# A change to a kernel

A Trainium2 kernel in raw Bass. Each change is traced through the code before it is run; then its result is given, and at the end why.

## The inputs

From the reference program:

~~~python
D_MODEL = 1024
BATCH = 1
SEQ = 512
DEPTH = 2
N_EVEN = (DEPTH + 1) // 2
N_ODD = DEPTH // 2
A_HEADS = 8
A_HEAD_DIM = 64
IDX_HEADS = 4
IDX_DIM = 64
TOPK_MAX = 256
Q_BLOCK = 128
B_HEADS = 4
B_DK = 64
B_DV = 128
GLA_RANK = 16
GLA_TAU = 16.0
GLA_CHUNK = 64
C_WIDTH = D_MODEL
CONV_WIDTH = 31
REL_BUCKETS = 32
REL_MAX_EXACT = 16
REL_MAX_DIST = 128
EPS = 1e-6
A_W = A_HEADS * A_HEAD_DIM
B_KW = B_HEADS * B_DK
B_VW = B_HEADS * B_DV
EVEN_SPLIT = [A_W, A_W, A_W, A_W,
              IDX_HEADS * IDX_DIM, IDX_DIM, IDX_HEADS,
              B_KW, B_KW, B_VW, B_VW, GLA_RANK]
EVEN_COLS = int(sum(EVEN_SPLIT))
ODD_SPLIT = [C_WIDTH, C_WIDTH, C_WIDTH]
ODD_COLS = int(sum(ODD_SPLIT))
MIX_W = A_W + B_VW
kernel_name = "hybrid_dsa_gla_conformer_block"
_drawn_inputs = setup_inputs
def setup_inputs(seed: int = 0) -> dict:
    key = jax.random.key(seed)
    ks = jax.random.split(key, 20)
    f32 = jnp.float32
    nrm = lambda k, shape, s: jax.random.normal(k, shape, f32) * s
    return {
        "x": nrm(ks[0], (BATCH, SEQ, D_MODEL), 1.0),
        "rel_bias": nrm(ks[1], (REL_BUCKETS, A_HEADS), 0.5),
        "norm_even": 1.0 + nrm(ks[2], (N_EVEN, D_MODEL), 0.02),
        "w_in_even": nrm(ks[3], (N_EVEN, D_MODEL, EVEN_COLS), D_MODEL ** -0.5),
        "w_gla_lr": nrm(ks[4], (N_EVEN, GLA_RANK, B_KW), GLA_RANK ** -0.5),
        "b_gla_lr": nrm(ks[5], (N_EVEN, B_KW), 0.1),
        "gla_norm": 1.0 + nrm(ks[6], (N_EVEN, B_DV), 0.02),
        "w_out_even": nrm(ks[7], (N_EVEN, MIX_W, D_MODEL), MIX_W ** -0.5),
        "norm_odd": 1.0 + nrm(ks[8], (N_ODD, D_MODEL), 0.02),
        "w_in_odd": nrm(ks[9], (N_ODD, D_MODEL, ODD_COLS), D_MODEL ** -0.5),
        "conv_w": nrm(ks[10], (N_ODD, CONV_WIDTH, C_WIDTH), CONV_WIDTH ** -0.5),
        "conv_b": nrm(ks[11], (N_ODD, C_WIDTH), 0.02),
        "conv_ln_g": 1.0 + nrm(ks[12], (N_ODD, C_WIDTH), 0.02),
        "conv_ln_b": nrm(ks[13], (N_ODD, C_WIDTH), 0.02),
        "w_out_odd": nrm(ks[14], (N_ODD, C_WIDTH, D_MODEL), C_WIDTH ** -0.5),
        "norm_f": 1.0 + nrm(ks[15], (D_MODEL,), 0.02),
    }
def setup_inputs(seed=0):
    import zlib
    import numpy as np
    out = dict(_drawn_inputs(seed))
    spreads = {}
    factors = {'norm_even': 2.949,
     'b_gla_lr': 2.97,
     'gla_norm': 6.568,
     'norm_odd': 6.336,
     'conv_b': 4.409,
     'conv_ln_g': 7.643,
     'conv_ln_b': 8.0,
     'norm_f': 2.864}
    for name, (base, spread) in spreads.items():
        noise = np.random.default_rng([zlib.crc32(name.encode()), seed]).standard_normal(out[name].shape)
        drawn = base * np.exp(spread * noise) if base else spread * noise
        out[name] = __import__('jax').numpy.asarray(drawn.astype(out[name].dtype))
    for name, factor in factors.items():
        out[name] = (out[name] * factor).astype(out[name].dtype)
    return out
~~~

## The kernel

This version passes the check below. Parts that the changes do not touch are left out, as marked.

~~~python
from contextlib import ExitStack
import concourse.bass as bass
from concourse import mybir
F32 = mybir.dt.float32
F32R = mybir.dt.float32r
BF16 = mybir.dt.bfloat16
I32 = mybir.dt.int32
U8 = mybir.dt.uint8
ALU = mybir.AluOpType
ACT = mybir.ActivationFunctionType
AX = mybir.AxisListType
P = 128
D = 1024
S = 512
KC = D // P
TB = S // P
HALF = S // 2
EPS = 1e-6
AH, AD = 8, 64
IH, ID = 4, 64
# ... lines 21 to 37 left out
C_QB = C_WI + IH
C_KB = C_QB + BH * DK
C_VB = C_KB + BH * DK
# ... lines 41 to 47 stand in the diff
    for d in range(S):
        if d < MAXEX:
            b = d
# ... lines 51 to 54 left out
def plan_slots():
    a = lambda m, c: ("a", (0,), [(0, m, c, 256)])
    b = lambda m, c, ks: [("b", ks[0:4], [(0, m, c, 512)]), ("b", ks[4:8], [(0, m, c, 512)])]
    up = tuple(range(KC))
    s = [("a", (0,), [(0, "e", C_QI, P), (P, "e", C_QI + P, P)]),
         ("a", (0,), [(0, "e", C_KI, ID + IH), (ID + IH, "e", C_LR, RANK)]),
         a("e", C_QB), a("e", C_KB)]
# ... lines 62 to 68 stand in the diff
    s += b("oo", 0, up) + b("oo", 512, up)
    return s
def hybrid_trunk(nc, x, rel_bias, norm_even, w_in_even, w_gla_lr, b_gla_lr, gla_norm, w_out_even,
                 norm_odd, w_in_odd, conv_w, conv_b, conv_ln_g, conv_ln_b, w_out_odd, norm_f, out):
# ... lines 73 to 81 stand in the diff
            if S_ODD <= j < S_OO:
                c0 = pieces[0][2]
                if c0 < D:
                    CHUNK[j] = c0 // P
                    evac_by += ["val", "act"]
                else:
                    GATE[j] = (c0 - 2 * D) // P
# ... lines 89 to 100 stand in the diff
        raw_full[j] = n_in[j % 2]
    ctx = ExitStack()
# ... lines 103 to 108 stand in the diff
        w_hi = [sb(f"w_hi{i}", [P, 2048], F32R) for i in range(3)]
        w_lo = [sb(f"w_lo{i}", [P, 2048], F32R) for i in range(3)]
        hT_hi = sb("hT_hi", [P, KC, S], F32R)
        hT_lo = sb("hT_lo", [P, KC, S], F32R)
        r_x = sb("r_x", [P, 4096])
        r_oa = sb("r_oa", [P, 2048])
# ... lines 115 to 124 stand in the diff
        ident_bf = sb("ident_bf", [P, P], BF16)
        ones = sb("ones", [P, P])
        level_mask = sb("level_mask", [P, 6, P], U8)
        NROW = CW + 4
        pvec = sb("pvec", [P, KC, NROW])
        pb3 = sb("pb3", [P, 4])
# ... lines 131 to 138 left out
        stat = sb("stat", [P, 16])
        half_sq = sb("half_sq", [P, 2 * TB])
# ... lines 141 to 153 left out
        x_t = r_x[:].rearrange("p (t d) -> p t d", t=TB)
# ... lines 155 to 195 left out
        prod = [r_g[:, 512 * i:512 * i + 512] for i in range(4)]
        pool_acc = [r_g[:, 2048 + 512 * i:2560 + 512 * i] for i in range(4)]
        quad_diag = [[r_vb[:, 1024 + P * (2 * i + a):1024 + P * (2 * i + a + 1)] for a in range(2)] for i in range(2)]
        u_rows = [t[:].rearrange("p (g t) -> p g t", g=4) for t in (r_att, r_ka)]
        ln_sq = [(r_qkb if c < 4 else r_va)[:, 512 * (c % 4):512 * (c % 4) + 512] for c in range(KC)]
# ... lines 201 to 206 stand in the diff
            last = bias_tab[:, h, w - 1:w]
            return bass.AP(last.tensor, last.offset, [list(last.ap[0]), [-1, w]])
        def cols_k(t, c0, c1):
            return t[:].rearrange("p (k n) -> p k n", k=KC)[:, :, c0:c1]
        def hx(tb, c):
            return (oa if c < 4 else ob)[:, tb, P * (c % 4):P * (c % 4) + P]
        bias_rows = nc.dram_tensor("bias_rows", [AH, S + P], F32, kind="Internal").ap()
        bank = [ctx.enter_context(nc.psum_tensor(f"bank{i}", [P, 512], F32)) for i in range(8)]
# ... lines 215 to 219 left out
        lr_zero = sem("lr_zero")
        raw_in = [sem(f"raw_in{i}") for i in range(2)]
# ... lines 222 to 227 stand in the diff
        pool_chain = sem("pool_chain")
        first_raw = sem("first_raw")
# ... lines 230 to 232 left out
        hi_ready = sem("hi_ready")
        lo_ready = sem("lo_ready")
        squares = sem("squares")
        half_squares = sem("half_squares")
        var_ready = sem("var_ready")
# ... lines 238 to 243 left out
        hT_in_bank = sem("hT_in_bank")
        hT_hi_ready = sem("hT_hi_ready")
        hT_ready = sem("hT_ready")
        half_used = sem("half_used")
        group_done = sem("group_done")
        act_emptied = sem("act_emptied")
        dve_emptied = sem("dve_emptied")
# ... lines 251 to 272 left out
        ob_summed = sem("ob_summed")
# ... lines 274 to 276 left out
        qk_done = sem("qk_done")
# ... lines 278 to 284 left out
        oa_emptied = sem("oa_emptied")
# ... lines 286 to 309 left out
        mixed_a = sem("mixed_a")
# ... lines 311 to 329 left out
        NSTEP = TB * AH
        ATT_S0 = S_GB
# ... lines 332 to 341 stand in the diff
            b = (4 + (FIRST[S_ODD] + c // 2) % 4) if half == 0 else c // 2
            return bank[b][:, HALF * (c % 2):HALF * (c % 2) + HALF]
# ... lines 344 to 351 stand in the diff
            return QUAD_CHUNKS.index(c) + 1
        block = ctx.enter_context(nc.Block())
        @block.sync
        def _(sp):
            x_rows = x[0].rearrange("(t p) d -> t p d", p=P)
            for t in (0, 1):
                sp.dma_start(x_t[:, t, :], x_rows[t]).then_inc(x_in[t], 16)
            sp.dma_start(even_rows[:], norm_even.rearrange("a (c p) -> (a c) p", p=P)).then_inc(even_in, 16)
            raw_0 = w_raw[0][:].rearrange("p (k n) -> p k n", k=KC)
            src_0 = WSRC["e"].rearrange("(k p) n -> p k n", p=P)[:, :, C_QI:C_QI + 2 * P]
            sp.dma_start(raw_0[:, 0:4, :], src_0[:, 0:4, :]).then_inc(first_raw, 16)
            sp.dma_start(raw_0[:, 4:KC, :], src_0[:, 4:KC, :]).then_inc(raw_in[0], 16)
            for t in (2, 3):
# ... lines 365 to 370 stand in the diff
                    if kind == "a":
                        dst = w_raw[j % 2][:].rearrange("p (k n) -> p k n", k=KC)[:, :, at:at + n]
                        src = WSRC[m].rearrange("(k p) n -> p k n", p=P)[:, :, c0:c0 + n]
# ... lines 374 to 376 left out
                    sp.dma_start(dst, src).then_inc(raw_in[j % 2], 16)
# ... lines 378 to 392 left out
            for j in range(3, NS):
                if j == 4:
                    sp.wait_ge(ki_ready, 1)
                    sp.dma_start(kiT[ID:2 * ID, :], kiT[0:ID, :]).then_inc(ki_twice, 16)
                if j == 5:
                    sp.wait_ge(rev_ready, 1)
                    sp.dma_start(bias_rows, bias_by_dist).then_inc(bias_stored, 16)
                if j in TABLE_HEADS:
                    sp.wait_ge(bias_stored, 16)
                    sp.wait_ge(normed, 2 * TB)
                    h0, h1 = TABLE_HEADS[j]
# ... lines 404 to 410 stand in the diff
                    sp.wait_ge(quad_rows_ready, 1)
                    for g in range(4):
                        for q in range(4):
                            sp.dma_start(quad_w[32 * q:32 * q + 32, g, :, :],
                                         quad_rows[32 * g:32 * g + 32, q, :, :]).then_inc(quad_w_in, 16)
                c = j - S_ODD - 4
                if c in QUAD_CHUNKS:
                    sp.wait_ge(u_ready, c + 1)
# ... lines 419 to 430 left out
            for t in range(TB):
                for half in range(2):
                    cols = slice(512 * half, 512 * half + 512)
# ... lines 434 to 437 left out
        def _(pool):
            chain = [0]
            def link(ins):
                chain[0] += 1
                ins.then_inc(pool_chain, 1)
                pool.wait_ge(pool_chain, chain[0])
# ... lines 444 to 459 left out
            def rsqrt(first, last, ready, value, done):
                pool.wait_ge(ready, value)
                nc.gpsimd.tensor_tensor(rstd[:, first:last], stat[:, first:last], minus_half[:, first:last],
                                        ALU.pow).then_inc(done, 1)
            def split_lo(j):
                pool.wait_ge(hi_ready, j)
                if j >= 3:
                    wait_slot_used(pool, j - 3)
                if j == 1:
# ... lines 469 to 475 stand in the diff
                if i == 0:
                    pool.wait_ge(hi_ready, j)
                    wait_slot_used(pool, j - 3)
                ins = nc.gpsimd.tensor_tensor(w_lo[j % 3][:, cols], w_raw[j % 2][:, cols],
                                              w_hi[j % 3][:, cols].bitcast(F32), ALU.subtract)
                if i == 3:
                    ins.then_inc(lo_ready, 1)
# ... lines 483 to 512 left out
            def diff(it):
# ... lines 514 to 518 left out
                if it == "k":
                    dv = dst.rearrange("p (b c) -> p b c", c=P)
                    bv = bsum.rearrange("p (b c) -> p b c", c=P)
                    last = bv[:, :, P - 1:P].to_broadcast([P, 8, P])
# ... lines 523 to 530 left out
            def add_products(c):
                for k in range(1, POOL_TAPS):
# ... lines 533 to 536 left out
                    nc.gpsimd.tensor_tensor(pool_acc[c % 4], pool_acc[c % 4], prod[m % 4], ALU.add).then_inc(pool_added, 1)
            def add_outputs():
                for i, (dst, a, b, c) in enumerate(((0, 0, 1, 2), (1, 2, 3, 4), (2, 4, 5, 6))):
                    pool.wait_ge(conv_done, c)
                    nc.gpsimd.tensor_tensor(prod[dst], conv_y(a), conv_y(b), ALU.add).then_inc(y_added, 1)
                    if i == 1:
                        pool.wait_ge(y_added, 2)
                        nc.gpsimd.tensor_tensor(prod[0], prod[0], prod[1], ALU.add).then_inc(y_added, 1)
# ... lines 545 to 551 stand in the diff
                    for i in range(3):
                        pool.wait_ge(lnsq_ready, 2 * i + 2)
                        nc.gpsimd.tensor_tensor(ln_sq[2 * i], ln_sq[2 * i], ln_sq[2 * i + 1],
                                                ALU.add).then_inc(lnsq_paired, 1)
# ... lines 556 to 589 left out
        def _(act):
            chain = [0]
            def link(ins):
                chain[0] += 1
# ... lines 594 to 612 stand in the diff
                    nc.scalar.activation(hT_hi[:, c, HALF * half:HALF * half + HALF], half_bank(half, c), ACT.Copy,
                                         scale=scale(c)).then_inc(hT_hi_ready, 1)
            def empty(g, dst, rows=P, scale=1.0, func=ACT.Copy):
                act.wait_ge(group_done, g + 1)
                nc.scalar.activation(dst, proj_bank(g)[0:rows, :], func, scale=scale).then_inc(act_emptied, 1)
            def row_square(t, buf):
                act.wait_ge(x_in[t], 16)
                nc.scalar.activation(buf, x_t[:, t, :], ACT.Square, accum_out=stat[:, t:t + 1]).then_inc(squares, 1)
# ... lines 621 to 642 left out
            def soft(n):
# ... lines 644 to 647 left out
                nc.scalar.activation(prob[n % 2][:, 0:w], logit[n % 2][:, 0:w], ACT.Exp, bias=neg_max[:, n:n + 1],
                                     accum_out=row_sum[:, n:n + 1]).then_inc(prob_ready, 1)
            for s_ in range(S_OE):
# ... lines 651 to 660 left out
                elif s_ == 2:
                    empty(g, qbT[:, 0:S], scale=DK ** -0.5)
                    act.wait_ge(wi_T, 1)
                    nc.scalar.activation(wi[:], bank[6][:, 0:TB * (RANK + IH)].rearrange(
                        "p (t c) -> p t c", t=TB)[:, :, 0:IH], ACT.Copy,
                        scale=ID ** -0.5 * IH ** -0.5).then_inc(wi_ready, 1)
# ... lines 667 to 693 left out
                elif S_QA <= s_ < S_VA:
                    its = ITEM_STEP.get(s_ + 1, [])
                    c = 2 * (s_ - S_QA) if s_ < S_KA else 2 * (s_ - S_KA)
                    if s_ == S_QA:
# ... lines 698 to 700 left out
                        for q in range(4):
                            rows = slice(32 * q, 32 * q + 32)
# ... lines 703 to 722 left out
                elif s_ >= ATT_S0:
# ... lines 724 to 734 left out
                    if s_ == S_GB + 1:
                        act.wait_ge(act_emptied, evacs_through(FIRST[S_GB] + 3, "act"))
                        nc.scalar.activation(r_vb[:], r_vb[:], ACT.Silu).then_inc(gates_silu, 1)
# ... lines 738 to 745 stand in the diff
                    n = TB * half + t
                    if n0 + n:
                        act.wait_ge(half_squares, n0 + n)
# ... lines 749 to 765 stand in the diff
                act.wait_ge(u_ready, c + 1)
                for k in range(POOL_TAPS):
                    tap, m = PE_TAPS + k, (POOL_TAPS - 1) * c + k - 1
                    src, w = upad[c % NPAD][:, tap:tap + S], pvec[:, c, tap:tap + 1]
# ... lines 770 to 781 left out
            for s_ in range(S_ODD, S_OO):
                split_hi(s_ + 2)
                g = FIRST[s_]
                if s_ in CHUNK:
# ... lines 786 to 790 left out
                    for a in range(N_QUADS[c]):
                        for q in range(4):
                            nc.scalar.activation(quad_diag[c % 2][a][:, 32 * q:32 * q + 32], ident_4[:], ACT.Copy,
                                                 scale=quad_w[:, q, a, c:c + 1]).then_inc(diag_ready, 1)
# ... lines 795 to 822 left out
            for c in range(KC):
# ... lines 824 to 827 left out
                else:
                    wait_slot_used(act, S_OO - 1)
# ... lines 830 to 832 left out
            for s_ in range(S_OO, NS - 2):
                split_hi(s_ + 2)
            def final_left(t):
                act.wait_ge(rstd_ready, 2 * TB + t + 1)
# ... lines 837 to 844 stand in the diff
            chain = [0]
            def link(ins):
                chain[0] += 1
                ins.then_inc(dve_chain, 1)
                dve.wait_ge(dve_chain, chain[0])
            def scale_rows(t, count):
                dve.wait_ge(rstd_ready, count)
                nc.vector.tensor_scalar(oa[:, t, :], x_t[:, t, 0:512], rstd[:, t:t + 1], None,
                                        ALU.mult).then_inc(normed, 1)
                nc.vector.tensor_scalar(ob[:, t, :], x_t[:, t, 512:], rstd[:, t:t + 1], None,
                                        ALU.mult).then_inc(normed, 1)
            def row_variance(t, n0, half):
                dve.wait_ge(half_squares, n0 + TB * half + t + 1)
                v = stat[:, t:t + 1]
                if half == 0:
                    link(nc.vector.tensor_scalar(v, half_sq[:, t:t + 1], 1.0 / D, EPS, ALU.mult, ALU.add))
# ... lines 861 to 872 stand in the diff
                    cols = slice(HALF * half, HALF * half + HALF)
                    nc.vector.scalar_tensor_tensor(
                        out=hT_lo[:, c, cols], in0=half_bank(half, c), scalar=scale(c),
                        in1=hT_hi[:, c, cols].bitcast(F32), op0=ALU.mult, op1=ALU.subtract).then_inc(hT_ready, 1)
# ... lines 877 to 910 left out
            for b in range(NB):
                lo_d, hi_d = starts[b], starts[b + 1]
                last = nc.vector.tensor_copy(bias_by_dist[:, P + lo_d:P + hi_d],
# ... lines 914 to 961 left out
            EARLY_ROUNDS = ROUNDS - 8
# ... lines 963 to 1092 left out
            dve.wait_ge(oa_emptied, TB - 1)
            nc.vector.tensor_tensor(oa[:, 0:TB - 1, :], oa[:, 0:TB - 1, :], gate_a[:, 0:TB - 1, :],
                                    ALU.mult).then_inc(mixed_a, 1)
            empty_oa(TB - 1)
            dve.wait_ge(oa_emptied, TB)
# ... lines 1098 to 1104 stand in the diff
                        g = FIRST[s0 + 2 * half] + t
                        dve.wait_ge(group_done, g + 1)
                        xs = x_t[:, t, 512 * half:512 * half + 512]
                        nc.vector.tensor_tensor(xs, proj_bank(g)[:], xs, ALU.add).then_inc(dve_emptied, 1)
# ... lines 1109 to 1111 left out
                        if half:
                            if t == 0:
                                for u in range(TB):
# ... lines 1115 to 1146 stand in the diff
                ins = nc.vector.memset(upad[i][:, 0:CW - 1], 0.0)
            link(ins)
            chunk_slots = sorted(CHUNK, key=lambda j: CHUNK[j])
            def glu(c):
                g = FIRST[chunk_slots[c]]
                dve.wait_ge(act_emptied, evacs_through(g + 1, "act"))
# ... lines 1153 to 1254 left out
                    norm_scale(c + 2)
            m_low(KC - 1)
# ... lines 1257 to 1263 stand in the diff
                dve.wait_ge(rstd_ready, 2 * TB + t + 1)
                dve.wait_ge(weighted, TB + t + 1)
                nc.vector.tensor_scalar(x_t[:, t, 512:], x_weighted[:, t, 512:], rstd[:, t:t + 1], None,
                                        ALU.mult).then_inc(y_right, 1)
            residual(S_OO, lambda t, half: row_variance(t, 2 * TB, half), final_rows, weigh)
# ... lines 1269 to 1282 stand in the diff
            def even_rows_in(t):
                half = t // 2
                if half:
                    pe.wait_ge(even_ready, 1)
                    pe.wait_ge(hT_ready, 4)
# ... lines 1288 to 1320 left out
            def slot_ready(j):
                pe.wait_ge(lo_ready, j + 1)
            def group_a(j, i, between={}, signal={}):
# ... lines 1324 to 1326 left out
                wh = w_hi[j % 3][:].rearrange("p (k n) -> p k n", k=KC)
                wl = w_lo[j % 3][:].rearrange("p (k n) -> p k n", k=KC)
                passes = ((wh, hT_hi), (wh, hT_lo), (wl, hT_hi))
                order = [(k, q) for k in range(KC) for q in range(3)]
# ... lines 1331 to 1337 left out
                        ins.then_inc(signal[n + 1], 1)
                ins.then_inc(group_done, 1)
# ... lines 1340 to 1346 stand in the diff
                wl = w_lo[j % 3][:].rearrange("p (k n) -> p k n", k=4)
                for i in range(*part):
                    k = ks[i]
                    if hT_base is not None:
                        pe.wait_ge(hT_ready, hT_base + (i if first else 4 + i) + 1)
                    for q, (h, w) in enumerate(((hT_hi, wh), (hT_hi, wl), (hT_lo, wh))):
                        ins = nc.tensor.matmul(proj_bank(g)[:], h[:, k, P * t:P * t + P], w[:, i, :],
                                               start=(first and i == 0 and q == 0), stop=(final and i == 3 and q == 2))
                if part[1] == 4:
                    if final:
                        ins.then_inc(group_done, 1)
                    elif t == TB - 1:
                        ins.then_inc(half_used, 1)
            def first_products(half, ks, q, begins=False, ends=False):
                wh = w_hi[0][:].rearrange("p (k n) -> p k n", k=KC)
                wl = w_lo[0][:].rearrange("p (k n) -> p k n", k=KC)
# ... lines 1363 to 1531 left out
            for s_ in range(3, S_OE):
# ... lines 1533 to 1544 left out
                else:
                    for t in range(TB):
                        for half in range(2):
# ... lines 1548 to 1550 left out
                            unit_b(s_, t, part=(2 * half, 2 * half + 2))
                            if n <= 0:
                                qk_pair(2 * n + 2)
                            if n >= 0:
# ... lines 1555 to 1583 stand in the diff
                    bank_free(g)
                cols = slice(HALF * half, HALF * half + HALF)
                wh = w_hi[S_ODD % 3][:].rearrange("p (k n) -> p k n", k=KC)
                wl = w_lo[S_ODD % 3][:].rearrange("p (k n) -> p k n", k=KC)
# ... lines 1588 to 1688 left out
    for i, (shape, dtype) in enumerate(_OUTS):
# ... lines 1690 to 1694 left out
~~~

## The check

Each version is built for the chip and then run in the instruction-level simulator with its race detector on. The run must end, and the outputs must be finite and agree with the reference within bounds. A version can fail by a data race, a semaphore race, a deadlock, NaN or inf, wrong values, a read of memory that it has not written, or a refusal by the build. The simulator fills memory that was never written with NaN and refuses most reads of bytes that still belong to an earlier tile.

## Change 1, to the kernel above

~~~diff
--- before.py
+++ after.py
@@ -41,7 +41,7 @@
 C_GB = C_VB + BH * DV
 C_LR = C_GB + BH * DV
 M_KI = ID + RANK + IH
-B_FIRST = (4, 5, 6, 7, 0, 1, 2, 3)
+MIX = ("late b", "late a", "s1", "s2", "s3", "early a", "s4")
 def bucket_starts():
     import math
     first = {}
@@ -62,7 +62,7 @@
     s += b("e", C_VB, up)
     s += [a("e", C_QA), a("e", C_QA + 256), a("e", C_KA), a("e", C_KA + 256)]
     s += b("e", C_VA, up) + b("e", C_GB, up) + b("e", C_GA, up)
-    s += b("oe", 0, B_FIRST) + b("oe", 512, B_FIRST)
+    s += [("s", up[4:8], [(0, "oe", 0, 512)]), ("s", up[0:4], [(0, "oe", 0, 512)])] + [("t", (), [])] * (len(MIX) - 2)
     vg = lambda c: ("a", (0,), [(0, "o", c * P, P), (P, "o", D + c * P, P)])
     gate = lambda n: a("o", 2 * D + n * 256)
     s += [vg(c) for c in range(KC)] + [gate(n) for n in range(4)]
@@ -73,9 +73,10 @@
     SLOTS = plan_slots()
     NS = len(SLOTS)
     WSRC = {"e": w_in_even[0], "oe": w_out_even[0], "o": w_in_odd[0], "oo": w_out_odd[0]}
-    S_VB, S_QA, S_KA, S_VA, S_GB, S_GA, S_OE, S_ODD, S_OO = 4, 6, 8, 10, 12, 14, 16, 20, 32
+    S_VB, S_QA, S_KA, S_VA, S_GB, S_GA, S_OE, S_ODD, S_OO = 4, 6, 8, 10, 12, 14, 16, 23, 35
     FIRST, evac_by = {}, []
     CHUNK, GATE = {}, {}
+    BEGINS = [j for j, slot in enumerate(SLOTS) if slot[0] == "b" and (j < S_OE) == (j % 2 == 0)]
     for j, (kind, ks, pieces) in enumerate(SLOTS):
         if kind == "a":
             FIRST[j] = len(evac_by)
@@ -89,12 +90,12 @@
                     evac_by += ["act", "act"]
             else:
                 evac_by += ["act"] if j == 1 else ["act", "act"]
-        elif j % 2 == 0:
+        elif j in BEGINS:
             FIRST[j] = FIRST[j + 1] = len(evac_by)
             evac_by += ["residual" if j >= S_OE else "act"] * TB
     def evacs_through(g, who):
         return sum(1 for e in evac_by[:g + 1] if e == who)
-    R_MIX, R_ODD, R_OUT = 2 * KC, 3 * KC, 5 * KC
+    R_ODD, R_OUT = 2 * KC, 4 * KC
     raw_full, n_in = {}, [0, 0]
     for j, (_, ks, pieces) in enumerate(SLOTS):
         n_in[j % 2] += 16 * len(pieces) if j else 16
@@ -103,6 +104,10 @@
     with ctx:
         def sb(name, shape, dt=F32):
             return ctx.enter_context(nc.sbuf_tensor(name, shape, dt))
+        def shared(name, shape):
+            with nc.sbuf_tensor(name, shape, F32) as plain:
+                pass
+            return plain, sb(name + "_split", shape, F32R)
         def sem(name):
             return ctx.enter_context(nc.semaphore(name))
         w_raw = [sb(f"w_raw{i}", [P, 2048]) for i in range(2)]
@@ -115,10 +120,10 @@
         r_ob = sb("r_ob", [P, 2048])
         r_qa = sb("r_qa", [P, 2048])
         r_ka = sb("r_ka", [P, 4 * (S + 4)])
-        r_va = sb("r_va", [P, 2048])
+        r_va, r_va_split = shared("r_va", [P, 2048])
         r_vb = sb("r_vb", [P, 2048])
         r_qkb = sb("r_qkb", [P, 2048])
-        r_g = sb("r_g", [P, 4096])
+        r_g, r_g_split = shared("r_g", [P, 4096])
         r_att = sb("r_att", [P, 4 * (S + 4)])
         neg_mask = sb("neg_mask", [P, 1280], BF16)
         ident = sb("ident", [P, P])
@@ -201,6 +206,12 @@
         gate_s = lambda c: (r_qa if c < 4 else r_ka)[:, 512 * (c % 4):512 * (c % 4) + 512]
         nf_row = r_att[:, 0:D]
         sq_junk = r_att[:, D:2 * D]
+        late_b = r_vb[:, 0:1024]
+        s1 = r_qkb[:, 0:1024]
+        s2, s2_lo, s2_hi = r_g[:, 1024:2048], r_g_split[:, 1024:2048], r_g_split[:, 2048:3072]
+        s3, s3_lo, s3_hi = r_g[:, 0:1024], r_g_split[:, 0:1024], r_g_split[:, 3072:4096]
+        s4, s4_lo, s4_hi = r_va[:, 0:1024], r_va_split[:, 0:1024], r_va_split[:, 1024:2048]
+        mix_junk = r_qkb[:, 1024:1536]
         AT_REL = KC * NROW + 4
         ROW_NO, ROW_CB, ROW_LG, ROW_LB = CW, CW + 1, CW + 2, CW + 3
         def bias_cols(h, w):
@@ -222,6 +233,22 @@
         bias_stored = sem("bias_stored")
         table_in = sem("table_in")
         x_again = sem("x_again")
+        b12_in = sem("b12_in")
+        b22_in = sem("b22_in")
+        t1_ready = sem("t1_ready")
+        t2_ready = sem("t2_ready")
+        t3_ready = sem("t3_ready")
+        t4_ready = sem("t4_ready")
+        mixed_T = sem("mixed_T")
+        mix_hi = sem("mix_hi")
+        mix_low = sem("mix_low")
+        late_kept = sem("late_kept")
+        s1_ready = sem("s1_ready")
+        s2_ready = sem("s2_ready")
+        s3_ready = sem("s3_ready")
+        s4_ready = sem("s4_ready")
+        mix_unit = sem("mix_unit")
+        mix_added = sem("mix_added")
         nf_in = sem("nf_in")
         out_done = sem("out_done")
         pool_const = sem("pool_const")
@@ -332,10 +359,16 @@
         def wait_slot_used(eng, j):
             if SLOTS[j][0] == "a":
                 eng.wait_ge(group_done, FIRST[j] + (1 if j == 1 else 2))
-            elif j % 2:
+            elif S_OE <= j < S_ODD:
+                eng.wait_ge(mix_unit, 2 * (j - S_OE) + 2)
+            elif j in BEGINS:
+                eng.wait_ge(half_used, BEGINS.index(j) + 1)
+            else:
                 eng.wait_ge(group_done, FIRST[j] + TB)
-            else:
-                eng.wait_ge(half_used, sum(1 for i in range(0, j + 1, 2) if SLOTS[i][0] == "b"))
+        def raw(j):
+            if S_OE + 2 <= j < S_ODD:
+                return {S_OE + 2: w_raw[0], S_OE + 3: r_qa, S_OE + 4: r_att, S_OE + 5: w_raw[1], S_OE + 6: r_ka}[j][:, 0:2048]
+            return w_raw[j % 2][:]
         def proj_bank(g):
             return bank[g % 4 + (4 if g >= FIRST[S_ODD] else 0)]
         def odd_bank(half, c):
@@ -344,8 +377,6 @@
         def even_bank(half, c):
             b = (4, 5, 6, 7)[c // 2] if half == 0 else (2, 3, 4, 5)[c // 2]
             return bank[b][:, HALF * (c % 2):HALF * (c % 2) + HALF]
-        def mixed_bank(n):
-            return (FIRST[S_OE] + n) % 4 if n < 4 else n
         m_bank = lambda c: bank[(2, 3, 0)[c % 3]]
         JOB = {S_ODD + 1 + c: c for c in range(KC)}
         def quad_no(c):
@@ -365,6 +396,8 @@
                 sp.dma_start(x_t[:, t, :], x_rows[t]).then_inc(x_in[t], 16)
             def load(j):
                 kind, ks, pieces = SLOTS[j]
+                if kind == "t":
+                    return
                 if j >= 2:
                     sp.wait_ge(lo_ready, j - 1)
                 for at, m, c0, n in pieces:
@@ -404,7 +437,14 @@
                     rows = bias_rows[h0:h1, 1:1 + S]
                     src = bass.AP(rows.tensor, rows.offset, [[1, P], [S + P, h1 - h0], [1, S]])
                     sp.dma_start(bias_tab[:, h0:h1, :], src).then_inc(table_in, 16)
+                if j == S_OE:
+                    sp.wait_ge(ob_summed, TB)
+                    sp.dma_start(r_att[:, 0:2048].rearrange("p (k n) -> p k n", k=4), WSRC["oe"].rearrange(
+                        "(k p) n -> p k n", p=P)[:, 4:KC, 512:1024]).then_inc(b12_in, 16)
                 if j == S_OE + 2:
+                    sp.wait_ge(qk_done, NSTEP)
+                    sp.dma_start(r_ka[:, 0:2048].rearrange("p (k n) -> p k n", k=4), WSRC["oe"].rearrange(
+                        "(k p) n -> p k n", p=P)[:, 0:4, 512:1024]).then_inc(b22_in, 16)
                     sp.wait_ge(logit_ready, NSTEP)
                     sp.dma_start(x_t, x[0].rearrange("(t p) d -> p t d", p=P)).then_inc(x_again, 16)
                 if j == 10:
@@ -469,7 +509,7 @@
                     v = lambda t: t[:].rearrange("p (k n) -> p k n", k=KC)[:, :, 0:M_KI]
                 else:
                     v = lambda t: t[:]
-                nc.gpsimd.tensor_tensor(v(w_lo[j % 3]), v(w_raw[j % 2]), v(w_hi[j % 3]).bitcast(F32),
+                nc.gpsimd.tensor_tensor(v(w_lo[j % 3]), v(raw(j)), v(w_hi[j % 3]).bitcast(F32),
                                         ALU.subtract).then_inc(lo_ready, 1)
             def quarter_lo(j, i):
                 cols = slice(512 * i, 512 * i + 512)
@@ -545,7 +585,15 @@
             for s_ in range(NS):
                 if s_ == S_OO - 3:
                     add_outputs()
-                if s_ == S_OE + 3:
+                if s_ == S_OE:
+                    pool.wait_ge(b12_in, 16)
+                    pool.wait_ge(lo_ready, S_OE + 1)
+                    nc.gpsimd.tensor_tensor(w_raw[0][:], r_att[:, 0:2048], w_raw[0][:], ALU.subtract).then_inc(t1_ready, 1)
+                    pool.wait_ge(t1_ready, 1)
+                    pool.wait_ge(b22_in, 16)
+                    nc.gpsimd.tensor_tensor(r_att[:, 0:2048], r_att[:, 0:2048], r_ka[:, 0:2048],
+                                            ALU.subtract).then_inc(t3_ready, 1)
+                if s_ == S_ODD - 1:
                     for t in range(TB):
                         rsqrt(t, t + 1, var_ready, TB + t + 1, rstd_ready)
                 if s_ == S_OO - 1:
@@ -594,19 +642,25 @@
                 ins.then_inc(act_chain, 1)
                 act.wait_ge(act_chain, chain[0])
             def split_hi(j):
-                act.wait_ge(raw_in[j % 2], raw_full[j])
+                if j == S_OE + 2:
+                    act.wait_ge(t1_ready, 1)
+                elif j == S_OE + 3:
+                    act.wait_ge(t2_ready, 1)
+                elif j == S_OE + 4:
+                    act.wait_ge(t3_ready, 1)
+                elif j == S_OE + 5:
+                    act.wait_ge(t4_ready, 1)
+                elif j == S_OE + 6:
+                    act.wait_ge(b22_in, 16)
+                else:
+                    act.wait_ge(raw_in[j % 2], raw_full[j])
                 if j >= 3:
                     wait_slot_used(act, j - 3)
                 if j == 1:
                     v = lambda t: t[:].rearrange("p (k n) -> p k n", k=KC)[:, :, 0:M_KI]
                 else:
                     v = lambda t: t[:]
-                nc.scalar.activation(v(w_hi[j % 3]), v(w_raw[j % 2]), ACT.Copy).then_inc(hi_ready, 1)
-            def hT_high(base, order, bank_of, scale):
-                for n, c in enumerate(order):
-                    act.wait_ge(hT_in_bank, base + n + 1)
-                    nc.scalar.activation(hT_hi[:, c, :], bank[bank_of(n)][:], ACT.Copy,
-                                         scale=scale(c)).then_inc(hT_hi_ready, 1)
+                nc.scalar.activation(v(w_hi[j % 3]), v(raw(j)), ACT.Copy).then_inc(hi_ready, 1)
             def half_high(base, half, half_bank, scale, chunks=range(KC)):
                 for c in chunks:
                     act.wait_ge(hT_in_bank, base + KC * half + c - c % 2 + 2)
@@ -738,8 +792,57 @@
             act.wait_ge(act_emptied, evacs_through(FIRST[S_GA] + 2, "act"))
             nc.scalar.activation(gate_a[:, 0:TB - 1, :], gate_a[:, 0:TB - 1, :], ACT.Silu).then_inc(gates_silu, 1)
             empty(FIRST[S_GA] + TB - 1, gate_a[:, TB - 1, :], func=ACT.Silu)
+            b_norm = pb3[:, 2:3]
+            def two_chunks(b):
+                return bank[b][:].rearrange("p (c t) -> p c t", c=2)
+            def four_chunks(t):
+                return t.rearrange("p (c t) -> p c t", c=4)
             wait_slot_used(act, S_OE - 1)
-            hT_high(R_MIX, B_FIRST, mixed_bank, lambda c: 1.0 if c < 4 else pb3[:, 2:3])
+            for n in range(2):
+                act.wait_ge(mixed_T, n + 1)
+                nc.scalar.activation(hT_hi[:, 4 + 2 * n:6 + 2 * n, HALF:S], two_chunks(n), ACT.Copy,
+                                     scale=b_norm).then_inc(mix_hi, 1)
+                nc.scalar.activation(late_b[:, 512 * n:512 * n + 512], bank[n][:], ACT.Copy,
+                                     scale=b_norm).then_inc(late_kept, 1)
+            for n in range(2):
+                act.wait_ge(mixed_T, 5 + n)
+                nc.scalar.activation(hT_hi[:, 2 * n:2 * n + 2, 0:HALF], two_chunks(4 + n), ACT.Copy).then_inc(mix_hi, 1)
+            split_hi(S_OE + 2)
+            for n in range(2):
+                act.wait_ge(mixed_T, 7 + n)
+                nc.scalar.activation(hT_hi[:, 2 * n:2 * n + 2, HALF:S], two_chunks(n), ACT.Copy).then_inc(mix_hi, 1)
+            act.wait_ge(s1_ready, 1)
+            nc.scalar.activation(hT_hi[:, 4:KC, 0:HALF], four_chunks(s1), ACT.Copy).then_inc(mix_hi, 1)
+            split_hi(S_OE + 3)
+            act.wait_ge(s2_ready, 2)
+            nc.scalar.activation(s2_hi, s2, ACT.Copy).then_inc(mix_hi, 1)
+            split_hi(S_OE + 4)
+            act.wait_ge(s3_ready, 2)
+            nc.scalar.activation(s3_hi, s3, ACT.Copy).then_inc(mix_hi, 1)
+            split_hi(S_OE + 5)
+            act.wait_ge(s4_ready, 2)
+            nc.scalar.activation(s4_hi, s4, ACT.Copy).then_inc(mix_hi, 1)
+            def mix_square(t, half, n, added):
+                act.wait_ge(mix_added, added)
+                if n:
+                    act.wait_ge(half_squares, n)
+                nc.scalar.activation(mix_junk, x_t[:, t, 512 * half:512 * half + 512], ACT.Square,
+                                     accum_out=half_sq[:, TB * half + t:TB * half + t + 1]).then_inc(half_squares, 1)
+            odd_row = lambda c: pvec[:, c, ROW_NO:ROW_NO + 1]
+            mix_square(2, 0, 0, 3)
+            mix_square(3, 0, 1, 4)
+            split_hi(S_OE + 6)
+            mix_square(0, 1, 2, 9)
+            mix_square(1, 1, 3, 10)
+            split_hi(S_ODD)
+            mix_square(0, 0, 4, 11)
+            mix_square(1, 0, 5, 12)
+            split_hi(S_ODD + 1)
+            mix_square(2, 1, 6, 13)
+            act.wait_ge(mix_unit, 12)
+            half_high(R_ODD, 0, odd_bank, odd_row)
+            mix_square(3, 1, 7, 14)
+            half_high(R_ODD, 1, odd_bank, odd_row)
             def row_squares(base, n0, half, squared=lambda t: None, rows=range(TB)):
                 for t in rows:
                     act.wait_ge(dve_emptied, base + TB * half + t + 1)
@@ -749,17 +852,6 @@
                     nc.scalar.activation(sq_junk[:, 0:512], x_t[:, t, 512 * half:512 * half + 512], ACT.Square,
                                          accum_out=half_sq[:, n:n + 1]).then_inc(half_squares, 1)
                     squared(t)
-            odd_row = lambda c: pvec[:, c, ROW_NO:ROW_NO + 1]
-            for s_ in range(S_OE, S_ODD):
-                split_hi(s_ + 2)
-                if s_ == S_ODD - 2:
-                    row_squares(0, 0, 0)
-            row_squares(0, 0, 1, rows=range(TB - 1))
-            act.wait_ge(group_done, FIRST[S_ODD - 1] + 2)
-            half_high(R_ODD, 0, odd_bank, odd_row)
-            row_squares(0, 0, 1, rows=(TB - 1,))
-            wait_slot_used(act, S_ODD - 1)
-            half_high(R_ODD, 1, odd_bank, odd_row)
             def products(c):
                 if c >= 4:
                     act.wait_ge(conv_done, c - 3)
@@ -837,8 +929,8 @@
                 act.wait_ge(weighted, t + 1)
                 nc.scalar.activation(x_t[:, t, 0:512], x_weighted[:, t, 0:512], ACT.Copy,
                                      scale=rstd[:, t:t + 1]).then_inc(y_left, 1)
-            row_squares(2 * TB, 2 * TB, 0)
-            row_squares(2 * TB, 2 * TB, 1, squared=lambda t: t and final_left(t - 1))
+            row_squares(0, 2 * TB, 0)
+            row_squares(0, 2 * TB, 1, squared=lambda t: t and final_left(t - 1))
             final_left(TB - 1)
         @block.vector
         def _(dve):
@@ -861,12 +953,6 @@
                 else:
                     nc.vector.scalar_tensor_tensor(out=v, in0=half_sq[:, TB + t:TB + t + 1], scalar=1.0 / D,
                                                    in1=v, op0=ALU.mult, op1=ALU.add).then_inc(var_ready, 1)
-            def hT_low(base, order, bank_of, scale):
-                for n, c in enumerate(order):
-                    dve.wait_ge(hT_hi_ready, base + n + 1)
-                    nc.vector.scalar_tensor_tensor(
-                        out=hT_lo[:, c, :], in0=bank[bank_of(n)][:], scalar=scale(c),
-                        in1=hT_hi[:, c, :].bitcast(F32), op0=ALU.mult, op1=ALU.subtract).then_inc(hT_ready, 1)
             def half_low(base, half, half_bank, scale, chunks=range(KC)):
                 for c in chunks:
                     dve.wait_ge(hT_hi_ready, base + KC * half + c - c % 2 + 2)
@@ -1098,7 +1184,78 @@
             dve.wait_ge(act_emptied, evacs_through(FIRST[S_GA] + TB - 1, "act"))
             nc.vector.tensor_tensor(oa[:, TB - 1, :], oa[:, TB - 1, :], gate_a[:, TB - 1, :],
                                     ALU.mult).then_inc(mixed_a, 1)
-            hT_low(R_MIX, B_FIRST, mixed_bank, lambda c: 1.0 if c < 4 else pb3[:, 2:3])
+            b_norm = pb3[:, 2:3]
+            def two_chunks(b):
+                return bank[b][:].rearrange("p (c t) -> p c t", c=2)
+            def four_chunks(t):
+                return t.rearrange("p (c t) -> p c t", c=4)
+            def low_of_bank(b, cs, cols, hi):
+                dve.wait_ge(mix_hi, hi)
+                nc.vector.scalar_tensor_tensor(out=hT_lo[:, cs, cols], in0=two_chunks(b), scalar=1.0,
+                                               in1=hT_hi[:, cs, cols].bitcast(F32), op0=ALU.mult,
+                                               op1=ALU.subtract).then_inc(mix_low, 1)
+            def low_in_place(s, s_lo, s_hi, hi):
+                dve.wait_ge(mix_hi, hi)
+                nc.vector.tensor_tensor(s_lo, s, s_hi.bitcast(F32), ALU.subtract).then_inc(mix_low, 1)
+            def mix_add(b, t, half, unit):
+                dve.wait_ge(mix_unit, unit)
+                xs = x_t[:, t, 512 * half:512 * half + 512]
+                nc.vector.tensor_tensor(xs, bank[b][:], xs, ALU.add).then_inc(mix_added, 1)
+            EARLY, LATE = slice(0, HALF), slice(HALF, S)
+            for n in range(2):
+                cs = slice(4 + 2 * n, 6 + 2 * n)
+                dve.wait_ge(late_kept, n + 1)
+                dve.wait_ge(mix_hi, n + 1)
+                nc.vector.tensor_tensor(hT_lo[:, cs, LATE], four_chunks(late_b)[:, 2 * n:2 * n + 2, :],
+                                        hT_hi[:, cs, LATE].bitcast(F32), ALU.subtract).then_inc(mix_low, 1)
+            for n in range(2):
+                cols = slice(512 * n, 512 * n + 512)
+                dve.wait_ge(mixed_T, 3 + n)
+                nc.vector.scalar_tensor_tensor(out=s3[:, cols], in0=bank[2 + n][:], scalar=b_norm, in1=late_b[:, cols],
+                                               op0=ALU.mult, op1=ALU.subtract).then_inc(s3_ready, 1)
+            for n in range(2):
+                cols = slice(512 * n, 512 * n + 512)
+                dve.wait_ge(mix_hi, 3 + n)
+                dve.wait_ge(s3_ready, n + 1)
+                nc.vector.tensor_tensor(s2[:, cols], bank[4 + n][:], s3[:, cols], ALU.add).then_inc(s2_ready, 1)
+            for n in range(2):
+                low_of_bank(4 + n, slice(2 * n, 2 * n + 2), EARLY, 3 + n)
+            for n in range(2):
+                low_of_bank(n, slice(2 * n, 2 * n + 2), LATE, 5 + n)
+            dve.wait_ge(s2_ready, 2)
+            nc.vector.tensor_tensor(s1, s2, late_b, ALU.add).then_inc(s1_ready, 1)
+            dve.wait_ge(t1_ready, 1)
+            dve.wait_ge(b22_in, 16)
+            nc.vector.tensor_tensor(r_qa[:], r_ka[:, 0:2048], w_raw[0][:], ALU.subtract).then_inc(t2_ready, 1)
+            dve.wait_ge(s1_ready, 1)
+            dve.wait_ge(mix_hi, 7)
+            nc.vector.tensor_tensor(hT_lo[:, 4:KC, EARLY], four_chunks(s1), hT_hi[:, 4:KC, EARLY].bitcast(F32),
+                                    ALU.subtract).then_inc(mix_low, 1)
+            for n in range(2):
+                cols = slice(512 * n, 512 * n + 512)
+                nc.vector.tensor_tensor(s4[:, cols], bank[n][:], s2[:, cols], ALU.subtract).then_inc(s4_ready, 1)
+            dve.wait_ge(x_again, 16)
+            dve.wait_ge(s4_ready, 2)
+            dve.wait_ge(s1_ready, 1)
+            low_in_place(s2, s2_lo, s2_hi, 8)
+            mix_add(6, 2, 0, 1)
+            mix_add(7, 3, 0, 2)
+            dve.wait_ge(t2_ready, 1)
+            dve.wait_ge(lo_ready, S_OE + 2)
+            nc.vector.tensor_tensor(w_raw[1][:], w_raw[1][:], r_qa[:], ALU.subtract).then_inc(t4_ready, 1)
+            dve.wait_ge(mix_added, 2)
+            mix_add(4, 2, 0, 3)
+            mix_add(5, 3, 0, 4)
+            dve.wait_ge(s2_ready, 2)
+            low_in_place(s3, s3_lo, s3_hi, 9)
+            mix_add(2, 0, 1, 5)
+            mix_add(3, 1, 1, 6)
+            mix_add(6, 2, 1, 7)
+            low_in_place(s4, s4_lo, s4_hi, 10)
+            mix_add(7, 3, 1, 8)
+            dve.wait_ge(mix_added, 6)
+            mix_add(6, 0, 1, 9)
+            mix_add(7, 1, 1, 10)
             def residual(s0, variance, scaled_rows, added=lambda t, half: None):
                 for half in range(2):
                     for t in range(TB):
@@ -1115,32 +1272,39 @@
                                     variance(u, 0)
                             variance(t, 1)
                 scaled_rows(TB - 1)
-            dve.wait_ge(x_again, 16)
-            def add_rows(half, t):
-                dve.wait_ge(group_done, FIRST[S_OE + 2 * half] + t + 1)
-                xs = x_t[:, t, 512 * half:512 * half + 512]
-                nc.vector.tensor_tensor(xs, proj_bank(FIRST[S_OE + 2 * half] + t)[:], xs, ALU.add).then_inc(dve_emptied, 1)
+            def mean_square(t):
+                first = 0 if t >= 2 else 1
+                dve.wait_ge(half_squares, t - 1 if t >= 2 else t + 3)
+                link(nc.vector.tensor_scalar(stat[:, t:t + 1], half_sq[:, TB * first + t:TB * first + t + 1], 1.0 / D, EPS,
+                                             ALU.mult, ALU.add))
+            def mix_variance(t):
+                last = 1 if t >= 2 else 0
+                dve.wait_ge(half_squares, 5 + t)
+                nc.vector.scalar_tensor_tensor(out=stat[:, t:t + 1], in0=half_sq[:, TB * last + t:TB * last + t + 1],
+                                               scalar=1.0 / D, in1=stat[:, t:t + 1], op0=ALU.mult,
+                                               op1=ALU.add).then_inc(var_ready, 1)
             odd_row = lambda c: pvec[:, c, ROW_NO:ROW_NO + 1]
             def odd_low(half, chunks):
                 half_low(R_ODD, half, odd_bank, odd_row, chunks)
-            for t in range(TB):
-                add_rows(0, t)
-            add_rows(1, 0)
-            for t in range(TB):
-                row_variance(t, 0, 0)
-            row_variance(0, 0, 1)
-            add_rows(1, 1)
+            mean_square(2)
+            mean_square(3)
+            mix_add(6, 0, 0, 11)
+            mean_square(0)
+            mean_square(1)
+            mix_variance(0)
+            mix_add(7, 1, 0, 12)
             scale_rows(0, TB + 1)
-            row_variance(1, 0, 1)
+            mix_variance(1)
             scale_rows(1, TB + 2)
-            add_rows(1, 2)
-            row_variance(2, 0, 1)
+            dve.wait_ge(mix_added, 8)
+            mix_add(2, 2, 1, 13)
+            mix_variance(2)
             odd_low(0, (0, 1))
             scale_rows(2, TB + 3)
             odd_low(0, (2, 3))
-            add_rows(1, 3)
+            mix_add(3, 3, 1, 14)
             odd_low(0, (4, 5, 6, 7))
-            row_variance(3, 0, 1)
+            mix_variance(3)
             scale_rows(3, TB + 4)
             odd_low(1, range(KC))
             for i in range(NPAD):
@@ -1257,7 +1421,7 @@
             dve.wait_ge(nf_in, 16)
             def weigh(t, half):
                 cols = slice(512 * half, 512 * half + 512)
-                dve.wait_ge(dve_emptied, 2 * TB + TB * half + t + 1)
+                dve.wait_ge(dve_emptied, TB * half + t + 1)
                 nc.vector.tensor_tensor(x_weighted[:, t, cols], x_t[:, t, cols], nf_row[:, cols],
                                         ALU.mult).then_inc(weighted, 1)
             def final_rows(t):
@@ -1269,14 +1433,6 @@
         @block.tensor
         def _(pe):
             pe.wait_ge(pool_chain, 2)
-            def transpose_blocks(order, blocks, ready, bank_of):
-                for n, t in blocks:
-                    ready(n, t)
-                    ins = nc.tensor.transpose(bank[bank_of(n)][:, P * t:P * t + P], hx(t, order[n]), ident[:])
-                    if t == TB - 1:
-                        ins.then_inc(hT_in_bank, 1)
-            LOW, HIGH = range(4), range(4, KC)
-            ROWS_1 = [(n, t) for part in (LOW, HIGH) for t in range(TB) for n in part]
             def keep_clock(n, dst):
                 for _ in range(n):
                     nc.tensor.matmul(dst[:, 0:P], ident_bf[:], ident_bf[:], start=True, stop=True)
@@ -1340,7 +1496,7 @@
             def unit_b(j, t, part=(0, 4), hT_base=None):
                 g = FIRST[j] + t
                 ks = SLOTS[j][1]
-                first, final = j % 2 == 0, j % 2 == 1
+                first, final = j in BEGINS, j not in BEGINS
                 if first and part[0] == 0:
                     bank_free(g)
                 wh = w_hi[j % 3][:].rearrange("p (k n) -> p k n", k=4)
@@ -1555,29 +1711,77 @@
                                 attend(n)
             attend(NSTEP - 1)
             pv(NSTEP - 1)
-            pe.wait_ge(act_emptied, evacs_through(FIRST[S_OE] - 1, "act"))
+            def quad_transposes(first_chunk, first_t, first_bank):
+                for n in range(2):
+                    for c in range(2):
+                        for t in range(2):
+                            at = HALF * c + P * t
+                            ins = nc.tensor.transpose(bank[first_bank + n][:, at:at + P],
+                                                      hx(first_t + t, first_chunk + 2 * n + c), ident[:])
+                    ins.then_inc(mixed_T, 1)
+            def mix_operand(n, i, t):
+                cols, early, late = slice(HALF * i + P * t, HALF * i + P * t + P), slice(P * t, P * t + P), \
+                    slice(HALF + P * t, HALF + P * t + P)
+                if MIX[n] in ("late a", "late b"):
+                    c = i + (4 if MIX[n] == "late b" else 0)
+                    return hT_hi[:, c, late], hT_lo[:, c, late]
+                if MIX[n] in ("early a", "s1"):
+                    c = i + (4 if MIX[n] == "s1" else 0)
+                    return hT_hi[:, c, early], hT_lo[:, c, early]
+                hi, lo = {"s2": (s2_hi, s2_lo), "s3": (s3_hi, s3_lo), "s4": (s4_hi, s4_lo)}[MIX[n]]
+                return hi[:, cols], lo[:, cols]
+            MIX_BANK = {"late b": 6, "late a": 4, "s1": 2, "s2": 6, "s3": 6, "early a": 6, "s4": 2}
+            SPLIT = {"late b": 2, "late a": 6, "s1": 7, "s2": 8, "s3": 9, "early a": 4, "s4": 10}
+            FREED = {"s2": 1, "s3": 7, "early a": 9, "s4": 5}
+            def mixed_unit(n, t):
+                name = MIX[n]
+                j = S_OE + n
+                if name == "late a":
+                    pe.wait_ge(mix_low, 4)
+                elif name == "s1":
+                    pe.wait_ge(s3_ready, 2)
+                elif name in FREED:
+                    pe.wait_ge(mix_added, FREED[name] + t)
+                b = bank[MIX_BANK[name] + t]
+                wh = w_hi[j % 3][:].rearrange("p (k n) -> p k n", k=4)
+                wl = w_lo[j % 3][:].rearrange("p (k n) -> p k n", k=4)
+                pe.wait_ge(mix_hi, SPLIT[name])
+                for q in range(3):
+                    if q == 2:
+                        pe.wait_ge(mix_low, SPLIT[name])
+                    for i in range(4):
+                        hi, lo = mix_operand(n, i, t)
+                        ins = nc.tensor.matmul(b[:], lo if q == 2 else hi, (wl if q == 1 else wh)[:, i, :],
+                                               start=(n < 3 and q == 0 and i == 0), stop=(q == 2 and i == 3),
+                                               skip_group_check=True)
+                ins.then_inc(mix_unit, 1)
+            pe.wait_ge(act_emptied, evacs_through(FIRST[S_GA] + TB - 1, "act"))
             pe.wait_ge(mixed_b, TB)
-            def rows_mixed(n, t):
-                if n >= 4:
-                    pe.wait_ge(mixed_a, 1 if t < TB - 1 else 2)
-                if n == 7:
-                    pe.wait_ge(oa_emptied, TB)
-            transpose_blocks(B_FIRST, ROWS_1, rows_mixed, mixed_bank)
+            quad_transposes(4, 2, 0)
+            quad_transposes(4, 0, 2)
+            pe.wait_ge(mixed_a, 1)
+            quad_transposes(0, 0, 4)
             def odd_rows(half):
                 if half:
-                    pe.wait_ge(dve_emptied, 2 * TB)
+                    pe.wait_ge(mix_added, 14)
                 for t in (2 * half, 2 * half + 1):
                     for c in range(KC):
                         pe.wait_ge(normed, 2 * (TB + t) + (1 if c < 4 else 2))
                         ins = nc.tensor.transpose(odd_bank(half, c)[:, P * (t % 2):P * (t % 2) + P], hx(t, c), ident[:])
                         if t % 2:
                             ins.then_inc(hT_in_bank, 1)
-            for s_ in range(S_OE, S_ODD):
-                slot_ready(s_)
-                for t in range(TB):
-                    if s_ == S_ODD - 1 and t == TB - 1:
+            for n in range(len(MIX)):
+                slot_ready(S_OE + n)
+                for t in range(2):
+                    if n == 0 and t == 1:
+                        pe.wait_ge(mix_low, 2)
+                        pe.wait_ge(late_kept, 2)
+                        pe.wait_ge(mixed_a, 2)
+                        quad_transposes(0, 2, 0)
+                        pe.wait_ge(oa_emptied, TB)
+                    if n == len(MIX) - 1 and t == 1:
                         odd_rows(0)
-                    unit_b(s_, t, hT_base=R_MIX if s_ < S_OE + 2 and t == 0 else None)
+                    mixed_unit(n, t)
             def group_half(i, half, between={}):
                 g = FIRST[S_ODD] + i
                 if half == 0:
~~~

### Trace

1. Hunks in order.
- `MIX` replaces `B_FIRST`. The "oe" slots become two "s" slots and five "t" slots. `S_ODD` goes 20→23, `S_OO` 32→35; `BEGINS` is added and `R_MIX` goes.
- `shared()` gives `r_va` and `r_g` an F32R alias. Views `late_b`, `s1`..`s4` and 16 semaphores are added.
- `wait_slot_used`, `raw(j)` and `load` learn the new kinds. SP loads two extra weight quarters into `r_att` and `r_ka`.
- Pool forms T1 and T3. ACT makes high parts and squares. DVE makes sums, low parts, T2, T4 and 14 `mix_add`s.
- PE does four-way transposes, and seven products in banks 2 to 7.
- Final-stage counts drop `2 * TB`.

2. Algebra. Let E and L be early and late rows, a and b the K halves, and Bkn the weight quarters. Slot 16 is B21 and slot 17 is B11. `b12_in` loads chunks 4..7, columns 512.., which is B22; `b22_in` loads B12. The names are swapped; does the use agree? T1 = B22−B21; T3 = B22−B12; T2 = B12−T1; T4 = B11−T2; slot 22 is B12. s3 = Eb−Lb, s2 = Ea+s3, s1 = Ea+Eb, s4 = La−s2.

3. Banks 6/7 hold Lb·B21, then add s2·T2 (call this U), then s3·T3, then Ea·T4. U = (Ea+Eb)B21+(Ea+Eb−Lb)(B12−B22). U+s3T3 = (Ea+Eb)B21+Ea(B12−B22). Adding Ea·T4 gives EaB11+EbB21, which units 11 and 12 add to rows 0,1 half 0. Rows 0,1 half 1 get s1T1 plus U+s3T3 = EaB12+EbB22. Rows 2,3 half 1 get U + s1T1 + s4B12 = LaB12+LbB22. Rows 2,3 half 0 get units 1..4. All four quarters are right.

4. PSUM flags: `start=(n < 3 ...)`. Products 0, 1 and 2 start banks 6/7, 4/5 and 2/3. Products 3, 4, 5 continue 6/7 and product 6 continues 2/3. The Trainium skill states that a matmul without the first flag adds where the bit is set, and permits a synchronised read in mid-group. Does any start fall between? `odd_rows(0)` writes banks 4 to 7 at n=6, after unit 12, and needs `normed` of rows 0 and 1, which follow adds 11 and 12. Banks 2/3 are untouched until `odd_rows(1)`, behind `mix_added` 14. Nothing clears a live sum.

5. Bank reuse. Unit t of s2 waits `mix_added` 1+t (reads of P are adds 1,2); s3 waits 7+t (U reads are 7,8); early a waits 9+t; s4 waits 5+t. "late a" waits `mix_low` 4, after both DVE reads of banks 4/5, with ACT's read behind `mix_hi` 4. s1 waits `s3_ready` 2. The second use of banks 0/1 waits `mix_low` 2 and `late_kept` 2. Bank 7 waits `oa_emptied` TB. Banks 4 to 6 follow `mixed_a` 1, the guard the removed `rows_mixed` put on them. The skill's bank-collision rule is met: ACT reads bank n before DVE's `low_of_bank`, through `mix_hi`.

6. Counts. ACT raises `mix_hi`: late b 1,2; early a 3,4; late a 5,6; s1 7; s2 8; s3 9; s4 10. DVE raises `mix_low` in the same order. `SPLIT` is 2, 6, 7, 8, 9, 4, 10: equal.

7. Squares in ACT order: (2,0)@3, (3,0)@4, (0,1)@9, (1,1)@10, (0,0)@11, (1,0)@12, (2,1)@13, (3,1)@14. Each waits for its half's last add. `mean_square` waits 1,2 for t=2,3 and 3,4 for t=0,1; `mix_variance` waits 5,6,7,8. Columns TB·half+t match. `half_squares` ends at 8, which is the final `n0`.

8. x hazards on DVE: the skill says that same-engine waits are often required. Add 3 rewrites what add 1 wrote: `mix_added` 2. Adds 9,10 rewrite 5,6: wait 6. Adds 13,14 rewrite 7,8: wait 8. `s3`, `s2`, `s1`, `s4` each have waits before they are read.

9. Weight memory. T1 overwrites `w_raw[0]` after `lo_ready` 17, so both reads of slot 16 have ended. T4 overwrites `w_raw[1]` after `lo_ready` 18. T2 reads `w_raw[0]` after `t1_ready`, before slot 19's split. `load(23)` waits `lo_ready` 22 (slot 21 consumed T4); `load(24)` waits 23, past slots 18 and 22. Empty pieces add nothing to `n_in`, so `raw_full` still matches.

10. Is Pool caught by its own waits? At `S_OE` it waits `lo_ready` 17, which Pool itself raises; the split call's place in the loop is left out. The earlier version put all rsqrts at s_=19, and row 3 there needed slot 19's product, so that version must issue slot s_'s low part before iteration s_'s rsqrts. The T1 block takes the same place, so 17 is reachable. At s_=22 slot 22's low part is likewise already issued, so units 13 and 14 can run.

11. Cycle check through the middle. ACT `split_hi(18)` needs T1; then mix_hi 5,6 need transposes 7,8, which PE issues after unit 1, needing only mix_hi 2 and mix_low 2. `split_hi(19)` needs T2 and unit 2. DVE then waits `mix_hi` 8, which comes before `split_hi(20)` (unit 4). s3_hi follows it; `split_hi(21)` needs T4, issued on DVE before the wait for 9, and unit 6. s4_hi feeds `low_in_place(s4)`, issued after add 7, while unit 7 needs mix_low 8 only. `split_hi(22)` needs unit 8; `split_hi(23)` unit 10; `split_hi(24)` unit 12. No cycle closes.

12. End: unit 13, add 13, square 7, then `half_high` half 0. PE runs `odd_rows(0)` before unit 14, and needs rows 0,1 normed, which DVE does before add 13. `half_high` half 0 overwrites early `hT_hi` after `mix_unit` 12, the last early reader; late columns were last read by unit 4. Closed.

13. In-place sums: `low_in_place(s2)` follows `s4_ready` 2 and `s1_ready`, so every reader of s2 is finished, and ACT's read is behind `mix_hi` 8. s3's reader is covered by `s2_ready` 2. `products` later writes `prod` in `r_g` only after ACT's `mix_unit` 12, past units 7..10. `mix_junk` rewrites wait `half_squares`.

14. Aliases: `shared` frees the plain tensor and takes an equal one at once, so a stack allocator gives the same bytes. F32 views are written and read under the plain name; s*_lo and s*_hi are written under the split name before PE reads them. Even at separate addresses the values would hold; space would then decide. Net planned growth is nil.

15. Old contents: `r_ka` and `r_qa` are overwritten behind `qk_done` NSTEP. `r_att` is loaded behind `ob_summed` TB; its readers are left out. `r_vb` is written after transposes that wait `mixed_b`; `r_va` after PE passed the last `pv`.

16. Renumbering: "s" and "t" slots add no groups, so `FIRST` falls by 8 and bank residues mod 4 stay. `BEGINS` gives 4, 10, 12, 14, 35, 37, in step with `half_used`. `R_ODD` is 16, as mixing no longer raises the hT counters. `dve_emptied` starts at the final stage, and every printed user drops 8. 23 % 3 equals 20 % 3.

17. No fault is found. The riskiest access is s2 accumulating into bank 6 after its partial sum is read, closed by `"s2": 1` with `pe.wait_ge(mix_added, FREED[name] + t)`. What remains is the left-out use of `r_att` and the aliasing. The forecast is a pass.

Verdict before the run: it passes the check (chance of passing: 80 in 100).

### Result

The version passed the check. It also gave the right result on a Trainium2 chip.

## Why change 1 passed

A near version failed with a data race:

~~~text
PsumBankConflict: PSUM bank conflict (core 0): PE WRITE(bank4) and the earlier DVE READ(bank4) both use PSUM bank 4, partitions 0-31, and nothing orders them: the earlier instruction is DVE instruction #423 and engine PE is only synchronized with DVE instructions through #422.
[cut]
~~~

From that version to this one:

~~~diff
--- before.py
+++ after.py
@@ -1236,4 +1236,6 @@
                 nc.vector.tensor_tensor(s4[:, cols], bank[n][:], s2[:, cols], ALU.subtract).then_inc(s4_ready, 1)
             dve.wait_ge(x_again, 16)
+            dve.wait_ge(s4_ready, 2)
+            dve.wait_ge(s1_ready, 1)
             low_in_place(s2, s2_lo, s2_hi, 8)
             mix_add(6, 2, 0, 1)
@@ -1245,9 +1247,9 @@
             mix_add(4, 2, 0, 3)
             mix_add(5, 3, 0, 4)
+            dve.wait_ge(s2_ready, 2)
             low_in_place(s3, s3_lo, s3_hi, 9)
             mix_add(2, 0, 1, 5)
             mix_add(3, 1, 1, 6)
             mix_add(6, 2, 1, 7)
-            dve.wait_ge(s4_ready, 2)
             low_in_place(s4, s4_lo, s4_hi, 10)
             mix_add(7, 3, 1, 8)
@@ -1736,5 +1738,5 @@
                 j = S_OE + n
                 if name == "late a":
-                    pe.wait_ge(s2_ready, 2)
+                    pe.wait_ge(mix_low, 4)
                 elif name == "s1":
                     pe.wait_ge(s3_ready, 2)
~~~

The tightest place is the first write of product 1, "late a", into bank 4. That bank still holds early rows, read by DVE twice: `s2[:, cols], bank[4 + n][:]`, which raises `s2_ready`, and then `low_of_bank(4 + n, ...)`, which raises `mix_low` to 3 and 4 for banks 4 and 5.

The near version waited `pe.wait_ge(s2_ready, 2)`. That covers both s2 adds, but not the two bank reads after them; the one on bank 4 stays unordered. `pe.wait_ge(mix_hi, SPLIT[name])` follows ACT only, and `mix_low` 6 is awaited only at `q == 2`, after the matmul with `start` has written. The message says PE is synchronized through DVE #422 while the read is #423. Likely #422 is the second s2 add and #423 is `low_of_bank` on bank 4.

The new line `pe.wait_ge(mix_low, 4)` follows both reads, since `mix_low` 1 and 2 are the late-b low parts. The other changed lines are waits of DVE on `s1_ready`, `s2_ready` and `s4_ready`, which DVE itself raises; they do not order PE's first write of "late a" behind these reads.

The rule is the skill's: two engines on one PSUM bank and quadrant at once collide, and must be kept apart by semaphore. The message reports a breach of it. The near version on a chip: not run.

The trace in hindsight. The forecast was right. Step 5 decided it: "late a" waits `mix_low` 4, "after both DVE reads of banks 4/5", which is the line the near version lacked. Step 17 ranks another access as riskiest, but the reasoning in step 5 closes the real one.

Two false wordings, both in step 11. First: "unit 7 needs mix_low 8 only". Unit 7 (n = 3, t = 0) also needs `lo_ready` 20, `mix_added` 1 and `mix_hi` 8. None of these needs add 7 or the s4 low part. Second: the way to transposes 7 and 8 is said to need "only mix_hi 2 and mix_low 2". PE also waits for `lo_ready` 17 before unit 1, and for `late_kept` 2 and `mixed_a` 2 before those transposes. None of these depends on the transposes, so the no-cycle finding stands.

Step 10 inferred Pool's left-out split order, and step 14 the allocator's reuse of freed bytes; step 15 left the readers of `r_att` open. The passing run shows no deadlock, space refusal or race from them, though it does not itself print the addresses.

To carry over. When a matmul product reuses a PSUM bank that another engine reads more than once, check that the wait before its first write counts the last of those reads, not an earlier one's semaphore.
